# A change to a kernel

A Trainium2 kernel in raw Bass. Each change is traced through the code before it is run; then its result is given, and at the end why.

## The inputs

From the reference program:

~~~python
D_MODEL = 1024
BATCH = 1
SEQ = 1024
DEPTH = 2
N_MIXERS = 2
N_ATTN_LAYERS = (DEPTH + 1) // 2
N_POOL_LAYERS = DEPTH // 2
N_HEADS = 8
HEAD_DIM = D_MODEL // (2 * N_HEADS)
V_DIM = 2 * HEAD_DIM
QK_WIDTH = 2 * N_HEADS * HEAD_DIM
ROT_DIM = HEAD_DIM // 4
ROPE_THETA = 500000.0
Q_BLOCK = 128
SUBLN_EPS = 1e-5
POOL_WINDOWS = (2, 4, 8, 16)
N_POOL_GROUPS = len(POOL_WINDOWS)
POOL_GROUP_DIM = D_MODEL // N_POOL_GROUPS
N_GROUPS = 4
EXPERTS_PER_GROUP = 8
N_EXPERTS = N_GROUPS * EXPERTS_PER_GROUP
TOP_K = 2
D_EXPERT = D_MODEL // 2
MOE_BLOCK = 128
ROUTER_BIAS_SCALE = 0.01
DEEPNORM_ALPHA = (2 * DEPTH) ** 0.25
DEEPNORM_BETA = (8 * DEPTH) ** -0.25
LN_EPS = 1e-5
CHUNK = 64
EPS = 1e-6
ROPE_THETA_2 = 10000.0
RET_HEADS = 4
RET_HEAD_DIM = 64
RET_WIDTH = RET_HEADS * RET_HEAD_DIM
MLA_HEADS = 8
MLA_NOPE = 64
MLA_ROPE = 32
MLA_V = 64
MLA_WIDTH = MLA_HEADS * MLA_V
MLA_Q_RANK = 256
MLA_KV_RANK = 128
GLA_HEADS = 4
GLA_DK = 32
GLA_DV = 64
GLA_KWIDTH = GLA_HEADS * GLA_DK
def setup_inputs(seed=0):
    out = dict(first_inputs(seed))
    for name, value in second_inputs(seed + 1).items():
        if name != "x":
            out[name + "_2"] = value
    return out
def setup_inputs(seed=0):
    import zlib
    import numpy as np
    out = dict(_drawn_inputs(seed))
    spreads = {}
    factors = {'attn_lk1': 3.566,
     'attn_lq2': 4.2,
     'attn_sub_g': 4.379,
     'pool_scale': 6.112,
     'moe_b_grp_router': 6.973,
     'moe_b_exp_router': 5.045,
     'norm_w_2': 6.9,
     'ada_b_2': 2.87,
     'mla_q_norm_2': 8.0,
     'w_uq_2': 2.723,
     'mla_kv_norm_2': 8.0,
     'gla_b_g2_2': 8.0,
     'gla_norm_2': 8.0,
     'final_norm_2': 2.874}
    for name, (base, spread) in spreads.items():
        noise = np.random.default_rng([zlib.crc32(name.encode()), seed]).standard_normal(out[name].shape)
        drawn = base * np.exp(spread * noise) if base else spread * noise
        out[name] = jnp.asarray(drawn.astype(out[name].dtype))
    for name, factor in factors.items():
        out[name] = (out[name] * factor).astype(out[name].dtype)
    return out
~~~

## The kernel

This version passes the check below. Parts that the changes do not touch are left out, as marked.

~~~python
import math
from contextlib import ExitStack
import numpy as np
import concourse.bass as bass
from concourse import mybir
F32 = mybir.dt.float32
I32 = mybir.dt.int32
ALU = mybir.AluOpType
ACT = mybir.ActivationFunctionType
AX = mybir.AxisListType
P = 128
SEQ = 1024
D = 1024
TILES = SEQ // P
KC = D // P
# ... lines 16 to 19 left out
QKV = 3 * D
# ... lines 21 to 26 left out
GROUPS, PER_GROUP = 4, 8
EXPERTS = GROUPS * PER_GROUP
DE = D // 2
OVER = 2 * SEQ // P
BLOCKS = EXPERTS + OVER
BCOLS = BLOCKS + 2
POOL_WINDOWS = (2, 4, 8, 16)
PG = D // len(POOL_WINDOWS)
# ... lines 35 to 47 left out
NCHUNK = 6
CW = IN_COLS // NCHUNK
def constant_parts():
    p = np.arange(P)[:, None]
    c = np.arange(P)[None, :]
    f = np.float32
    parts = {
        "ident": (p == c).astype(f),
        "causal": np.where(c > p, f(NEG), f(0)),
        "chunked": np.where((c >= CH) & (p < CH), f(NEG), f(0)),
        "before": (p < c).astype(f),
        "iota": np.broadcast_to(np.arange(P, dtype=f), (P, P)),
        "token": (p + P * np.arange(TILES)[None, :]).astype(f),
    }
    inv = f(500000.0) ** (-np.arange(0, ROT, 2, dtype=f) / f(ROT))
    ang = np.arange(SEQ, dtype=f)[:, None] * inv[None, :].astype(f)
# ... lines 64 to 72 stand in the diff
    parts["decay"] = (np.exp(lg[None, :, None] * np.abs(i - j)) * scale).reshape(P, -1)
    head = 2 * np.arange(2)[None, :, None] + (np.arange(P) // RD)[:, None, None]
    parts["rqw"] = np.exp(lg[head] * (np.arange(P)[None, None, :] % CH + 1.0)).reshape(P, -1)
    parts["rkw"] = np.exp(lg[None, :] * (CH - 1.0 - np.arange(P)[:, None] % CH)) * scale
    parts["ra"] = np.exp(CH * lg[head[:, :, 0]])
    parts["rbd"] = (p // RD == c // RD).astype(f)
    parts["gbd"] = (p // GDK == np.arange(GH * GDV)[None, :] // GDV).astype(f)
    parts["ghead"] = (p // GDK == np.arange(GH)[None, :]).astype(f)
# ... lines 81 to 86 stand in the diff
    def __enter__(self):
        self.stack = ExitStack()
        self.sems = []
        return self
    def sb(self, name, shape, dt=F32):
        return self.stack.enter_context(self.nc.sbuf_tensor(f"{self.name}_{name}", shape, dt))
    def ps(self, name, shape):
        return self.stack.enter_context(self.nc.psum_tensor(f"{self.name}_{name}", shape, F32))
    def sem(self, name):
        s = self.nc.alloc_semaphore(f"{self.name}_{name}")
        self.sems.append(s)
        return s
    def __exit__(self, *exc):
        self.stack.close()
        if exc[0] is None:
            self.nc.clear_and_free_semaphores(self.sems)
            self.nc.all_engine_barrier()
class Chain:
    def __init__(self, eng, sem, base=0):
        self.eng, self.sem, self.base, self.n = eng, sem, base, 0
    def __call__(self, ins):
        self.n += 1
        ins.then_inc(self.sem, 1)
        return ins
    def wait(self):
        self.eng.wait_ge(self.sem, self.base + self.n)
def rows(ap, i):
    return ap[i * P:(i + 1) * P, :] if isinstance(i, int) else ap[bass.ds(i * P, P), :]
def load_columns(eng, w, src, c, width, ready):
    s = slice(c * width, (c + 1) * width)
    eng.dma_start(w[:, :, s], src[:, s].rearrange("(k p) n -> p k n", p=P)).then_inc(ready, 16)
# ... lines 118 to 120 left out
def phase_qkv(nc, K, x, w_qkv, qkv, y=None):
    with Phase(nc, "qkv") as ph:
# ... lines 123 to 129 left out
        w_in = [ph.sem(f"w_in{c}") for c in range(NCHUNK)]
        x_in, tp_ready, xT_ready = (ph.sem(n) for n in ("x_in", "tp_ready", "xT_ready"))
        acc_ready, row_ready, stored, rope = (ph.sem(n) for n in ("acc_ready", "row_ready", "stored", "rope"))
        rot_done, zero_set, zeroed = ph.sem("rot_done"), ph.sem("zero_set"), ph.sem("zeroed")
        zero = ph.sb("zero", [P, D])
        with nc.Block() as block:
# ... lines 136 to 159 left out
            def _(pe):
                with pe.Fori(0, TILES) as i:
# ... lines 162 to 168 left out
                    for c in range(NCHUNK):
                        pe.wait_ge(w_in[c], 16)
# ... lines 171 to 208 left out
def phase_attention(nc, K, name, q, k, v, out, maps, dk, dv, mask, scale, lam_parts=None, sub_g=None):
# ... lines 210 to 214 left out
    with Phase(nc, name) as ph:
# ... lines 216 to 224 left out
        qk_in, v_in, tp_ready, tp_copied, s_ready, exp_done, bias_ready, a_ready, o_ready, o_done, stored, own = (
            ph.sem(n) for n in ("qk_in", "v_in", "tp_ready", "tp_copied", "s_ready", "exp_done", "bias_ready",
                                "a_ready", "o_ready", "o_done", "stored", "own"))
        out_ready = o_done
        if diff:
            lq = ph.sb("lq", [P, 4, HD])
            lt = ph.sb("lt", [P, 2, HD])
            ls = ph.sb("ls", [P, 4])
# ... lines 233 to 236 left out
            l_in, l_sum, l_exp, ms_ready, rstd_ready, normed = (
                ph.sem(n) for n in ("l_in", "l_sum", "l_exp", "ms_ready", "rstd_ready", "normed"))
            out_ready = normed
        with nc.Block() as block:
            @block.sync
            def _(sp):
# ... lines 243 to 251 left out
                if diff:
                    for n, part in enumerate(lam_parts):
                        sp.dma_start(lq[:, n, :], part.partition_broadcast(P)).then_inc(l_in, 16)
                    sp.dma_start(gsub[:, :], sub_g.partition_broadcast(P)).then_inc(l_in, 16)
# ... lines 256 to 311 left out
            def _(act):
# ... lines 313 to 315 left out
                if diff:
                    act.wait_ge(l_sum, 1)
                    act.activation(ls[:, 2:4], ls[:, 0:2], ACT.Exp).then_inc(l_exp, 1)
                with act.Fori(0, HEADS) as h:
                    g = 0
                    def copy_group(dst, n, rows_):
                        nonlocal g
                        act.wait_ge(tp_ready, G * h + g + 1)
                        act.copy(dst, tp[0:rows_, g % 2, 0:n, :]).then_inc(tp_copied, 1)
# ... lines 325 to 343 left out
            def _(dve):
# ... lines 345 to 347 left out
                if diff:
# ... lines 349 to 354 left out
                    dve.reduce_sum(ls[:, 0:2], lt[:, :, :], axis=AX.X).then_inc(l_sum, 1)
# ... lines 356 to 427 left out
def with_constants(nc, stack, consts, body):
    parts = constant_parts()
    width = sum(a.shape[1] for a in parts.values())
    held = stack.enter_context(nc.sbuf_tensor("constants", [P, width], F32))
    K, at = {}, 0
    for name, a in parts.items():
        K[name] = held[:, at:at + a.shape[1]]
        at += a.shape[1]
    SETTLED.append(nc.alloc_semaphore("settled"))
    with Phase(nc, "load") as ph:
        loaded = ph.sem("loaded")
# ... lines 439 to 444 left out
def diff_attention(nc, K, qkv, lam_parts, sub_g, mix):
    def heads(base, width, ap=None):
        return lambda h: (ap if ap is not None else qkv)[:, bass.ds(h * width + base, width)].rearrange("(t p) c -> p t c", p=P)
    phase_attention(nc, K, "diff", heads(0, VD), heads(D, VD), heads(2 * D, VD), heads(0, VD, mix), 2, HD, VD,
# ... lines 449 to 453 left out
    dve.scalar_tensor_tensor(out[:, :], out[:, :], rstd[:, 0:1], gb[:, 1, :], ALU.mult, ALU.add).then_inc(h_ready, 1)
def layer_norm_steps(dve, ch, r, stats, mv, ms_ready):
    for c in range(2):
        ch(dve.bn_stats(stats[:, c, :], r[:, c * HALF:(c + 1) * HALF]))
    ch.wait()
    settle(dve)
# ... lines 460 to 466 stand in the diff
        wr = ph.sb("wr", [P, KC, NL])
        br = ph.sb("br", [P, NL])
        gb = ph.sb("gb", [P, 2, D])
        xin, res, r, hn = (ph.sb(n, [P, D]) for n in ("x", "res", "r", "hn"))
        xT, hT = ph.sb("xT", [P, KC, P]), ph.sb("hT", [P, KC, P])
# ... lines 472 to 476 left out
        w_in = [ph.sem(f"w_in{c}") for c in range(2)]
        small_in, x_in, res_in, tp_ready, tp_copied, acc_ready, r_ready = (ph.sem(n) for n in (
            "small_in", "x_in", "res_in", "tp_ready", "tp_copied", "acc_ready", "r_ready"))
        ms_ready, rstd_ready, h_ready, lg_ready, lg_done, stored, own = (ph.sem(n) for n in (
            "ms_ready", "rstd_ready", "h_ready", "lg_ready", "lg_done", "stored", "own"))
        with nc.Block() as block:
            @block.sync
            def _(sp):
                sp.dma_start(xin[:, :], mix[0:P, :]).then_inc(x_in, 16)
                for c in range(2):
                    load_columns(sp, w, w_out, c, HALF, w_in[c])
                sp.dma_start(res[:, :], h_in[0:P, :]).then_inc(res_in, 16)
                for n, row in enumerate((g, b)):
                    sp.dma_start(gb[:, n, :], row.partition_broadcast(P)).then_inc(small_in, 16)
                sp.dma_start(wr[:, :, 0:GROUPS], w_gr.rearrange("(k p) n -> p k n", p=P)).then_inc(small_in, 16)
# ... lines 492 to 497 stand in the diff
                    sp.wait_ge(r_ready, 2 * i + 4)
                    sp.dma_start(res[:, :], rows(h_in, i + 1)).then_inc(res_in, 16)
                    sp.wait_ge(h_ready, i + 1)
                    sp.dma_start(rows(h_out, i), hn[:, :]).then_inc(stored, 16)
                turn(0, 2)
                with sp.Fori(1, TILES - 1) as i:
                    turn(i, 4 * i)
                sp.wait_ge(h_ready, TILES)
                sp.dma_start(rows(h_out, TILES - 1), hn[:, :]).then_inc(stored, 16)
                sp.wait_ge(stored, 16 * (TILES + 1))
            @block.tensor
            def _(pe):
                def transposes(src, n):
                    for bnk in range(2):
                        pe.wait_ge(tp_copied, 2 * n + bnk + 1)
                        for k in range(4):
                            last = nc.tensor.transpose(tp[:, bnk, k, :], src[:, (4 * bnk + k) * P:(4 * bnk + k + 1) * P], K["ident"])
                        last.then_inc(tp_ready, 1)
                def product(i, c):
                    pe.wait_ge(w_in[c], 16)
# ... lines 518 to 522 left out
                def route(i, copied):
# ... lines 524 to 545 left out
                pe.wait_ge(small_in, 16 * 6)
# ... lines 547 to 553 left out
            def _(act):
                act.sem_inc(tp_copied, 1)
                act.sem_inc(tp_copied, 1)
                def copies(dst, n):
                    for bnk in range(2):
                        act.wait_ge(tp_ready, 2 * n + bnk + 1)
                        act.copy(dst[:, 4 * bnk:4 * bnk + 4, :], tp[:, bnk, :, :]).then_inc(tp_copied, 1)
# ... lines 561 to 568 left out
            def _(dve):
# ... lines 570 to 585 left out
                def put_logits(i):
                    dve.wait_ge(lg_ready, i + 1)
                    dve.tensor_tensor(logits[:, bass.ds(i, 1), :], lg[:, 0:1, 0:NL], br[:, :].unsqueeze(1), ALU.add).then_inc(lg_done, 1)
                dve.wait_ge(small_in, 16 * 6)
# ... lines 590 to 601 left out
def phase_route(nc, K, name, logits, gates, dest_i, tok_i, blk_i, pairs_i):
    T = TILES
    NL = GROUPS + EXPERTS
    with Phase(nc, name) as ph:
# ... lines 606 to 617 left out
        A = ph.sb("A", [P, T, 2, P])
# ... lines 619 to 627 left out
        own, m_ready, ranked, exp_in, exp_out, ab_ready, tok_ready = (ph.sem(n) for n in (
            "own", "m_ready", "ranked", "exp_in", "exp_out", "ab_ready", "tok_ready"))
        with nc.Block() as block:
# ... lines 631 to 639 left out
                nc.tensor.matmul(pr[:, :, :], K["before"], M[:, :, :], start=True, stop=False)
# ... lines 641 to 649 left out
            def _(dve):
# ... lines 651 to 727 left out
                for t in range(T):
                    for c, (s, b) in enumerate(((s1, b1), (s2, b2))):
                        ch(dve.tensor_scalar(A[:, t, c, :], K["iota"], s[:, t:t + 1], None, ALU.is_equal))
# ... lines 731 to 742 left out
                step(dve.reduce_sum(bexp[:, EXPERTS:BCOLS], over[:, :, :], axis=AX.X))
                step(dve.tensor_copy(bexp[:, 0:EXPERTS], K["iota"][:, 0:EXPERTS]))
                step(dve.tensor_copy(blk_i[:, :], bexp[:, :]))
                ts(sevens[:, :], sevens[:, :], 2.0, ALU.mult)
                ts(sevens[:, :], sevens[:, :], tot[:, 0:1], ALU.is_lt)
                step(dve.reduce_sum(tot[:, 1:2], sevens[:, :], axis=AX.X))
                ts(tot[:, 1:2], tot[:, 1:2], float(EXPERTS // 2), ALU.add)
# ... lines 750 to 760 stand in the diff
        sg, hh = ph.sb("sg", [P, DE]), ph.sb("hh", [P, DE])
        hT = ph.sb("hT", [P, FC, P])
        ysb = ph.sb("y", [P, 2, D])
        tp = ph.ps("tp", [P, 2, 4, P])
        gp, up = ph.ps("gp", [P, HALF]), ph.ps("up", [P, HALF])
        hp = ph.ps("hp", [P, FC, P])
        yp = ph.ps("yp", [P, 2, HALF])
        gu_in = [ph.sem(f"gu_in{u}") for u in range(2)]
        d_in = [ph.sem(f"d_in{u}") for u in range(2)]
        x_in, idx_ready, tp_ready, xT_ready, g_ready, gu_ready, silu_done, h_ready, hp_ready, hT_ready = (
            ph.sem(n) for n in ("x_in", "idx_ready", "tp_ready", "xT_ready", "g_ready", "gu_ready", "silu_done",
                                "h_ready", "hp_ready", "hT_ready"))
        y_ready, y_done = ph.sem("y_ready"), ph.sem("y_done")
        stored = [ph.sem(f"stored{u}") for u in range(2)]
        def pairs(eng):
            return eng.value_load(pairs_i[0:1, 0:1], min_val=EXPERTS // 2, max_val=BLOCKS // 2)
        with nc.Block() as block:
# ... lines 778 to 792 stand in the diff
                def gather(b, u):
                    pool.tensor_copy(idx[:, u, :], tok_i[:, bass.ds(b, 1)] if not isinstance(b, int) else tok_i[:, b:b + 1]).then_inc(idx_ready, 1)
                    pool.wait_ge(idx_ready, b + 1)
                    settle(pool)
                    pool.indirect_dma_start(out=xg[:, u, :], out_offset=None, in_=h,
                                            in_offset=bass.IndirectOffsetOnAxis(ap=idx[:, u, :], axis=0)).then_inc(x_in, 16)
                gather(0, 0)
                with pool.Fori(0, n) as p:
# ... lines 801 to 807 left out
            def _(pe):
# ... lines 809 to 819 left out
                with pe.Fori(0, n) as p:
                    for u in range(2):
                        b = 2 * p + u
                        pe.wait_ge(gu_in[u], 32 * p + 32)
# ... lines 824 to 836 left out
                        pe.wait_ge(d_in[u], 16 * p + 16)
# ... lines 838 to 845 left out
            def _(act):
# ... lines 847 to 854 left out
                with act.Fori(0, n) as p:
                    for u in range(2):
# ... lines 857 to 862 left out
                        act.dma_start(y[bass.ds(b * P, P), :], ysb[:, u, :]).then_inc(stored[u], 16)
# ... lines 864 to 883 left out
def phase_combine(nc, K, name, h, y, gates, dest_i, g, b, out):
    with Phase(nc, name) as ph:
# ... lines 886 to 891 left out
        small_in, idx_ready, scaled, used, ms_ready, rstd_ready, h_ready, own = (
            ph.sem(n) for n in ("small_in", "idx_ready", "scaled", "used", "ms_ready", "rstd_ready", "h_ready", "own"))
        h_in, y_in, stored = ([ph.sem(f"{n}{u}") for u in range(2)] for n in ("h_in", "y_in", "stored"))
        PAIRS = TILES // 2
        with nc.Block() as block:
            @block.sync
            def _(sp):
                def load(i, u):
                    sp.dma_start(hin[:, u, :], rows(h, i)).then_inc(h_in[u], 16)
# ... lines 901 to 905 left out
                for n, row in enumerate((g, b)):
                    sp.dma_start(gb[:, n, :], row.partition_broadcast(P)).then_inc(small_in, 16)
# ... lines 908 to 918 left out
            def _(pool):
                pool.memset(half[:, :], -0.5).then_inc(rstd_ready, 1)
                pool.wait_ge(rstd_ready, 1)
                def gather(i, u):
                    col = slice(i, i + 1) if isinstance(i, int) else bass.ds(i, 1)
                    pool.tensor_copy(idx[:, u, :, :], dest_i[:, :, col]).then_inc(idx_ready, 1)
                    pool.wait_ge(idx_ready, i + 1)
                    settle(pool)
                    for c in range(2):
                        pool.indirect_dma_start(out=yin[:, u, c, :], out_offset=None, in_=y,
                                                in_offset=bass.IndirectOffsetOnAxis(ap=idx[:, u, c, :], axis=0)).then_inc(y_in[u], 16)
# ... lines 930 to 943 left out
            def _(act):
                with act.Fori(0, PAIRS) as p:
                    for u in range(2):
                        i = 2 * p + u
                        act.wait_ge(h_in[u], 16 * p + 16)
# ... lines 949 to 951 left out
            def _(dve):
                dve.wait_ge(small_in, 32)
# ... lines 954 to 956 left out
                with dve.Fori(0, PAIRS) as p:
                    for u in range(2):
# ... lines 959 to 961 left out
                        dve.wait_ge(y_in[u], 32 * p + 32)
                        ch(dve.scalar_tensor_tensor(r[:, u, :], yin[:, u, 0, :], gates[:, 0, bass.ds(i, 1)], r[:, u, :], ALU.mult, ALU.add))
                        ch.wait()
                        dve.scalar_tensor_tensor(r[:, u, :], yin[:, u, 1, :], gates[:, 1, bass.ds(i, 1)], r[:, u, :],
                                                 ALU.mult, ALU.add).then_inc(used, 1)
                        dve.wait_ge(used, i + 1)
# ... lines 968 to 974 stand in the diff
    with Phase(nc, "pool") as ph:
        w = ph.sb("w", [P, KC, D])
        wg = ph.sb("wg", [P, NG, CG, PG])
        lsb = ph.sb("ls", [P, D])
        xin = ph.sb("x", [P, D])
# ... lines 980 to 985 stand in the diff
        up = ph.ps("up", [P, 2, HALF])
        yp = ph.ps("yp", [P, 2, HALF])
        w_in_s, small_in, x_in, tp_ready, tp_copied, u_ready, u_copied, p_ready, y_ready, y_done, stored, own, padded = (
            ph.sem(n) for n in ("w_in", "small_in", "x_in", "tp_ready", "tp_copied", "u_ready", "u_copied", "p_ready",
                                "y_ready", "y_done", "stored", "own", "padded"))
        with nc.Block() as block:
            @block.sync
            def _(sp):
                sp.dma_start(xin[:, :], h[0:P, :]).then_inc(x_in, 16)
                for k in range(KC):
                    sp.dma_start(w[:, k, :], w_in[k * P:(k + 1) * P, :]).then_inc(w_in_s, 16)
# ... lines 997 to 1002 stand in the diff
                for g in range(NG):
                    sp.wait_ge(y_done, 2 + TILES // 2 * (g + 1))
                    sp.dma_start(mix[:, g * PG:(g + 1) * PG].rearrange("(t p) c -> p t c", p=P), ysb[:, :, :]).then_inc(stored, 16)
                sp.wait_ge(stored, 16 * NG)
            @block.tensor
            def _(pe):
                with pe.Fori(0, TILES) as i:
                    pe.wait_ge(x_in, 16 * i + 16)
                    for b in range(2):
                        pe.wait_ge(tp_copied, 2 * i + b + 1)
                        for k in range(4):
# ... lines 1014 to 1020 stand in the diff
                        pe.wait_ge(u_copied, 2 * ct + c + 1)
                        for k in range(KC):
                            last = nc.tensor.matmul(up[:, c, :], w[:, k, ct * P:(ct + 1) * P], hT[:, k, c * HALF:(c + 1) * HALF],
                                                    start=(k == 0), stop=(k == KC - 1))
                        last.then_inc(u_ready, 1)
                def outputs(g):
                    pe.wait_ge(p_ready, CG * (g + 1))
                    for t in range(TILES):
                        if t % 2 == 0:
                            pe.wait_ge(y_done, TILES // 2 * g + t // 2 + 1)
                        for k in range(CG):
                            last = nc.tensor.matmul(yp[:, t // 2 % 2, t % 2 * PG:(t % 2 + 1) * PG], pT[:, k, t * P:(t + 1) * P],
                                                    wg[:, g, k, :], start=(k == 0), stop=(k == CG - 1))
# ... lines 1034 to 1037 left out
                for g in range(NG):
                    if g + 1 < NG:
# ... lines 1040 to 1044 left out
            def _(act):
                act.sem_inc(tp_copied, 2)
                act.sem_inc(u_copied, 2)
                with act.Fori(0, TILES) as i:
                    for b in range(2):
                        act.wait_ge(tp_ready, 2 * i + b + 1)
                        act.activation(hT[:, 4 * b:4 * b + 4, bass.ds(i * P, P)], tp[:, b, :, :], ACT.Copy).then_inc(tp_copied, 1)
                act.wait_ge(padded, 1)
                for ct in range(KC):
                    if ct > 0:
                        act.wait_ge(p_ready, ct)
                    for c in range(2):
                        act.wait_ge(u_ready, 2 * ct + c + 1)
                        act.copy(u[:, PADW + c * HALF:PADW + (c + 1) * HALF], up[:, c, :]).then_inc(u_copied, 1)
            @block.vector
            def _(dve):
                ch = Chain(dve, own)
                ch(dve.memset(s[:, :, 0:PADW], 0.0))
                dve.memset(u[:, 0:PADW], 0.0).then_inc(padded, 1)
                ch.wait()
                dve.wait_ge(padded, 1)
                dve.sem_inc(y_done, 2)
                def window(ct):
                    g = ct // CG
                    dve.wait_ge(u_copied, 2 * ct + 4)
                    src, step, n = u[:, :], 1, 0
                    while step < POOL_WINDOWS[g]:
# ... lines 1072 to 1078 stand in the diff
                    dve.tensor_tensor(pT[:, ct % CG, :], s[:, n % 2, PADW:], u[:, PADW:], ALU.subtract).then_inc(p_ready, 1)
                    dve.wait_ge(p_ready, ct + 1)
                def outputs(g):
                    if g > 0:
                        dve.wait_ge(stored, 16 * g)
                    for t in range(0, TILES, 2):
# ... lines 1085 to 1091 stand in the diff
                    outputs(g)
                    if g + 1 < NG:
                        window(CG * (g + 1))
                        window(CG * (g + 1) + 1)
def phase_modulation(nc, K, name, c, ada_w, ada_b, norm_w, mod):
    with Phase(nc, name) as ph:
        w = ph.sb("w", [P, KC, 3 * D])
        cs = ph.sb("c", [P, KC])
        cb = ph.sb("cb", [P, KC, P])
        bb = ph.sb("bb", [P, 3 * D])
        nw = ph.sb("nw", [P, D])
        acc = ph.ps("acc", [P, NCHUNK, HALF])
        w_in, c_in, b_in, c_ready, c_act, acc_ready, own = (ph.sem(n) for n in (
            "w_in", "c_in", "b_in", "c_ready", "c_act", "acc_ready", "own"))
        with nc.Block() as block:
            @block.sync
            def _(sp):
                with nc.allow_non_contiguous_dma(reason="one column of c"):
                    sp.dma_start(cs[:, :], c.rearrange("o (k p) -> p (o k)", p=P)).then_inc(c_in, 16)
                for k in range(KC):
                    sp.dma_start(w[:, k, :], ada_w[k * P:(k + 1) * P, :]).then_inc(w_in, 16)
                sp.dma_start(bb[:, :], ada_b.partition_broadcast(P)).then_inc(b_in, 16)
                sp.dma_start(nw[:, :], norm_w.partition_broadcast(P)).then_inc(b_in, 16)
                sp.wait_ge(w_in, 16 * KC)
# ... lines 1116 to 1122 left out
            def _(pe):
                pe.wait_ge(c_ready, 1)
                for k in range(KC):
                    pe.wait_ge(w_in, 16 * KC)
# ... lines 1127 to 1145 left out
def phase_angles(nc, K, positions, tabs):
# ... lines 1147 to 1151 left out
    with Phase(nc, "angles") as ph:
# ... lines 1153 to 1156 left out
        p_in, own, r_ready, t_ready = (ph.sem(n) for n in ("p_in", "own", "r_ready", "t_ready"))
# ... lines 1158 to 1191 left out
def phase_project(nc, K, name, x, w_in, q_norm, w_uq, kv_norm, w_ukv, mod, tabs, proj, mq, mk, mkv):
    AB = 3
    with Phase(nc, name) as ph:
# ... lines 1195 to 1211 left out
        w_ready = [ph.sem(f"w_in{c}") for c in range(NCHUNK)]
# ... lines 1213 to 1215 left out
        (small_in, x_in, x_sq, h_step, h_ready, tp_ready, tp_copied, acc_ready, row_copied, ms_ready, lr_ready,
         lat_ready, lt_ready, latT_ready, lp_ready, lp_copied, row_done, row_stored, mla_done, mla_stored, own) = (
            ph.sem(n) for n in names)
        col = {n: row[:, a:b] for n, (a, b) in COLS.items()}
        with nc.Block() as block:
            @block.sync
            def _(sp):
# ... lines 1223 to 1225 left out
                sp.dma_start(ln[:, 0:MQR], q_norm.partition_broadcast(P)).then_inc(small_in, 16)
                sp.dma_start(ln[:, MQR:], kv_norm.partition_broadcast(P)).then_inc(small_in, 16)
                sp.dma_start(wq[:, :, :], w_uq.rearrange("(k p) n -> p k n", p=P)).then_inc(small_in, 16)
                sp.dma_start(wkv[:, :], w_ukv).then_inc(small_in, 16)
# ... lines 1230 to 1235 left out
                def store_mla(i):
                    sp.wait_ge(mla_done, i + 1)
                    for dst, src in ((mq, q_sb), (mk, k_sb), (mkv, kv_sb)):
                        sp.dma_start(rows(dst, i), src[:, :, :].rearrange("p h c -> p (h c)")).then_inc(mla_stored, 16)
# ... lines 1240 to 1281 left out
            def _(pe):
# ... lines 1283 to 1302 left out
                def latents(i):
                    pe.wait_ge(small_in, 64)
# ... lines 1305 to 1334 left out
            def _(act):
# ... lines 1336 to 1355 left out
                def latent_chunks(i):
                    act.wait_ge(mla_stored, 48 * i + 48)
                    for c in range(4):
                        act.wait_ge(lp_ready, 4 * i + c + 1)
                        dst = q_sb if c < 2 else kv_sb
                        n = MH // 2
                        act.copy(dst[:, c % 2 * n:(c % 2 + 1) * n, :],
                                 lp[:, c % 2, 0:n * dst.shape[-1]].rearrange("p (h c) -> p h c", h=n)).then_inc(lp_copied, 1)
# ... lines 1364 to 1386 left out
            def _(dve):
# ... lines 1388 to 1402 left out
                def first_part(i, base):
# ... lines 1404 to 1423 left out
                    dve.wait_ge(small_in, 64)
# ... lines 1425 to 1456 left out
def phase_mix_out(nc, K, name, proj, mla_o, x, w_g2, b_g2, gla_norm, w_out, mod, final_norm, out):
    final = final_norm is not None
    with Phase(nc, name) as ph:
# ... lines 1460 to 1492 left out
        S = {n: ph.sem(n) for n in (
# ... lines 1494 to 1500 left out
        with nc.Block() as block:
            @block.sync
            def _(sp):
# ... lines 1504 to 1521 left out
                sp.dma_start(g2[:, :], w_g2).then_inc(S["small_in"], 16)
                with nc.allow_non_contiguous_dma(reason="one bias per partition"):
                    sp.dma_start(bg[:, :], b_g2.rearrange("o (p a) -> p (o a)", a=1)).then_inc(S["small_in"], 16)
                sp.dma_start(gn[:, :], gla_norm.partition_broadcast(P)).then_inc(S["small_in"], 16)
                if final:
                    sp.dma_start(fn[:, :], final_norm.partition_broadcast(P)).then_inc(S["small_in"], 16)
                for k in range(KC):
                    sp.dma_start(w[:, k, :], w_out[k * P:(k + 1) * P, :]).then_inc(S["w_in"], 16)
# ... lines 1530 to 1540 left out
            def _(pool):
# ... lines 1542 to 1546 left out
                pool.wait_ge(S["small_in"], 64 if final else 48)
# ... lines 1548 to 1570 left out
            def _(pe):
                T, M = nc.tensor.transpose, nc.tensor.matmul
                def open_tile(i):
# ... lines 1574 to 1580 left out
                    pe.wait_ge(S["small_in"], 64 if final else 48)
# ... lines 1582 to 1589 left out
                def mixed_transposes(i):
# ... lines 1591 to 1595 left out
                    pe.wait_ge(S["w_in"], 16 * KC)
# ... lines 1597 to 1651 left out
            def _(act):
# ... lines 1653 to 1666 left out
                def gates(i):
# ... lines 1668 to 1696 left out
            def _(dve):
# ... lines 1698 to 1700 left out
                def residual(i, c):
# ... lines 1702 to 1710 left out
                    if c == 1:
                        ch.wait()
                        if final:
# ... lines 1714 to 1717 left out
                            dve.tensor_scalar(fs[:, 1:2], fs[:, 0:1], 1.0 / D, RMS_EPS, ALU.mult, ALU.add).then_inc(S["fs_ready"], 1)
# ... lines 1719 to 1805 left out
                dve.wait_ge(S["small_in"], 64 if final else 48)
                dve.wait_ge(S["pool_own"], 4)
                tile(0)
                with dve.Fori(1, TILES) as i:
# ... lines 1810 to 1813 left out
def program(nc, A, consts, out):
    def scratch(name, *shape):
        return nc.dram_tensor(f"scratch_{name}", shape, F32, kind="Internal").ap()
    qkv, mix, y = scratch("qkv", SEQ, QKV), scratch("mix", SEQ, D), scratch("y", BLOCKS * P, D)
    h = [scratch(f"h{n}", SEQ, D) for n in range(4)]
    proj, mla_o, x1 = scratch("proj", SEQ, IN_COLS), scratch("mla_o", SEQ, MH * MV), scratch("x1", SEQ, D)
    mq, mk, mkv = scratch("mq", SEQ, MH * MQ), scratch("mk", SEQ, MH * MQ), scratch("mkv", SEQ, MH * (NOPE + MV))
    with ExitStack() as stack:
        def held(name, shape, dt=F32):
            return stack.enter_context(nc.sbuf_tensor(name, shape, dt))
        logits = held("logits", [P, TILES, GROUPS + EXPERTS])
        gates, dest_i = held("gates", [P, 2, TILES]), held("dest_i", [P, 2, TILES], I32)
        tok_i, blk_i, pairs_i = held("tok_i", [P, BCOLS], I32), held("blk_i", [P, BCOLS], I32), held("pairs_i", [P, 1], I32)
# ... lines 1827 to 1845 stand in the diff
            for l in range(2):
                r = slice(l, l + 1)
                phase_modulation(nc, K, f"mod{l}", A["c_2"], A["ada_w_2"][l], A["ada_b_2"][r, :], A["norm_w_2"][r, :], mod)
                phase_project(nc, K, f"project{l}", src, A["w_in_2"][l], A["mla_q_norm_2"][r, :], A["w_uq_2"][l],
                              A["mla_kv_norm_2"][r, :], A["w_ukv_2"][l], mod, tabs, proj, mq, mk, mkv)
                mla_attention(nc, K, f"mla{l}", mq, mk, mkv, mla_o)
                phase_mix_out(nc, K, f"mixout{l}", proj, mla_o, src, A["gla_w_g2_2"][l], A["gla_b_g2_2"][r, :],
                              A["gla_norm_2"][r, :], A["w_out_2"][l], mod,
                              A["final_norm_2"].rearrange("(a n) -> a n", a=1) if l == 1 else None, out[0] if l == 1 else x1)
                src = x1
        with_constants(nc, stack, consts, body)
_INS = ["x", "attn_w_qkv", "attn_w_o", "attn_lq1", "attn_lk1", "attn_lq2", "attn_lk2", "attn_sub_g", "pool_w_in",
        "pool_w_grp", "pool_scale", "pool_w_out", "ln_g", "ln_b", "moe_w_grp_router", "moe_b_grp_router",
        "moe_w_exp_router", "moe_b_exp_router", "moe_w_gate", "moe_w_up", "moe_w_down", "c_2", "positions_2",
        "norm_w_2", "ada_w_2", "ada_b_2", "w_in_2", "mla_q_norm_2", "w_uq_2", "mla_kv_norm_2", "w_ukv_2",
        "gla_w_g2_2", "gla_b_g2_2", "gla_norm_2", "w_out_2", "final_norm_2"]
def kernel(**inputs):
    import concourse.bacc as bacc
    from concourse.bass_utils import run_bass_kernel_spmd
    nc = bacc.Bacc("TRN2", target_bir_lowering=False, num_devices=1)
    arrays, args = {}, {}
    for name in _INS:
        a = np.ascontiguousarray(inputs[name])
        arrays[f"in_{name}_dram"] = a
        args[name] = nc.dram_tensor(f"in_{name}_dram", a.shape, mybir.dt.from_np(a.dtype), kind="ExternalInput").ap()
# ... lines 1871 to 1876 stand in the diff
    return r.results[0]["out_0_dram"]
~~~

## The check

Each version is built for the chip and then run in the instruction-level simulator with its race detector on. The run must end, and the outputs must be finite and agree with the reference within bounds. A version can fail by a data race, a semaphore race, a deadlock, NaN or inf, wrong values, a read of memory that it has not written, or a refusal by the build. The simulator fills memory that was never written with NaN and refuses most reads of bytes that still belong to an earlier tile.

## Change 1, to the kernel above

~~~diff
--- before.py
+++ after.py
@@ -64,9 +64,6 @@
     for name, t in (("rcos", np.cos(ang)), ("rsin", np.sin(ang))):
         parts[name] = t.astype(f).reshape(TILES, P, ROT // 2).transpose(1, 0, 2).reshape(P, -1)
     parts["inv"] = np.broadcast_to(f(10000.0) ** (-np.arange(RD // 2, dtype=f) / f(RD // 2)), (P, RD // 2))
-    t = np.arange(SEQ)
-    parts["invcount"] = np.concatenate(
-        [np.broadcast_to((1.0 / np.minimum(t + 1, w)).astype(f), (P, SEQ)) for w in POOL_WINDOWS], axis=1)
     lg = np.log1p(-np.exp2(-5.0 - np.arange(RH, dtype=f))).astype(np.float64)
     j, i = np.arange(P)[:, None, None] % CH, np.arange(CH)[None, None, :]
     scale = RD ** -0.5
@@ -81,6 +78,9 @@
     parts["scan"] = np.broadcast_to((np.arange(P) % CH != 0).astype(f), (P, P))
     parts["past"] = (np.arange(CH)[None, :] >= p % CH).astype(f)
     return {n: np.ascontiguousarray(a, dtype=f) for n, a in parts.items()}
+def inverse_counts():
+    t = np.arange(SEQ)
+    return np.stack([1.0 / np.minimum(t + 1, w) for w in POOL_WINDOWS]).astype(np.float32).reshape(1, -1)
 class Phase:
     def __init__(self, nc, name):
         self.nc, self.name = nc, name
@@ -460,7 +460,7 @@
     ch(dve.bn_aggr(mv[:, :], stats[:, :, :]))
     ch.wait()
     dve.tensor_scalar(mv[:, 1:2], mv[:, 1:2], LN_EPS, None, ALU.add).then_inc(ms_ready, 1)
-def phase_out_norm(nc, K, name, mix, w_out, h_in, g, b, w_gr, b_gr, w_er, b_er, h_out, logits):
+def phase_out_norm(nc, K, name, mix, w_out, h_in, g, b, w_gr, b_gr, w_er, b_er, h_out, logits, weights=None):
     NL = GROUPS + EXPERTS
     with Phase(nc, name) as ph:
         w = ph.sb("w", [P, KC, D])
@@ -492,6 +492,8 @@
                 sp.dma_start(wr[:, :, GROUPS:NL], w_er.rearrange("(k p) n -> p k n", p=P)).then_inc(small_in, 16)
                 sp.dma_start(br[:, 0:GROUPS], b_gr.partition_broadcast(P)).then_inc(small_in, 16)
                 sp.dma_start(br[:, GROUPS:NL], b_er.partition_broadcast(P)).then_inc(small_in, 16)
+                if weights is not None:
+                    weights.load_first(sp)
                 def turn(i, transposed):
                     sp.wait_ge(tp_ready, transposed)
                     sp.dma_start(xin[:, :], rows(mix, i + 1)).then_inc(x_in, 16)
@@ -750,11 +752,29 @@
                 step(dve.tensor_copy(pairs_i[:, :], tot[:, 1:2]))
                 dve.wait_ge(tok_ready, 1)
                 step(dve.tensor_copy(tok_i[:, :], pt[:, :]))
-def phase_experts(nc, K, name, h, w_gate, w_up, w_down, tok_i, blk_i, pairs_i, y):
+class ExpertWeights(Phase):
+    def __init__(self, nc, name, w_gate, w_up, w_down):
+        super().__init__(nc, name)
+        self.sources = (w_gate, w_up), w_down
+    def __enter__(self):
+        super().__enter__()
+        self.wg, self.wu = self.sb("wg", [P, 2, KC, DE]), self.sb("wu", [P, 2, KC, DE])
+        self.wd = self.sb("wd", [P, 2, DE // P, D])
+        self.gu_in, self.d_in = ([self.sem(f"{n}{u}") for u in range(2)] for n in ("gu_in", "d_in"))
+        return self
+    def load_gate_up(self, sp, e, u):
+        for src, dst in zip(self.sources[0], (self.wg, self.wu)):
+            sp.dma_start(dst[:, u, :, :], src[bass.ds(e, 1), :, :].rearrange("o (k p) n -> p (o k) n", p=P)).then_inc(self.gu_in[u], 16)
+    def load_down(self, sp, e, u):
+        sp.dma_start(self.wd[:, u, :, :], self.sources[1][bass.ds(e, 1), :, :].rearrange("o (k p) n -> p (o k) n", p=P)).then_inc(self.d_in[u], 16)
+    def load_first(self, sp):
+        for u in range(2):
+            self.load_gate_up(sp, u, u)
+            self.load_down(sp, u, u)
+def phase_experts(nc, K, name, h, weights, tok_i, blk_i, pairs_i, y):
     FC = DE // P
     with Phase(nc, name) as ph:
-        wg, wu = ph.sb("wg", [P, 2, KC, DE]), ph.sb("wu", [P, 2, KC, DE])
-        wd = ph.sb("wd", [P, 2, FC, D])
+        wg, wu, wd, gu_in, d_in = weights.wg, weights.wu, weights.wd, weights.gu_in, weights.d_in
         idx = ph.sb("idx", [P, 2, 1], I32)
         xg = ph.sb("xg", [P, 2, D])
         xT = ph.sb("xT", [P, KC, P])
@@ -778,15 +798,14 @@
             @block.sync
             def _(sp):
                 n = pairs(sp)
-                with sp.Fori(0, n) as p:
+                with sp.Fori(1, n) as p:
                     for u in range(2):
                         b = 2 * p + u
                         e = sp.value_load(blk_i[0:1, bass.ds(b, 1)], min_val=0, max_val=EXPERTS - 1)
                         sp.wait_ge(gu_ready, b + 1)
-                        for src, dst in ((w_gate, wg), (w_up, wu)):
-                            sp.dma_start(dst[:, u, :, :], src[bass.ds(e, 1), :, :].rearrange("o (k p) n -> p (o k) n", p=P)).then_inc(gu_in[u], 16)
+                        weights.load_gate_up(sp, e, u)
                         sp.wait_ge(y_ready, 2 * b + 2)
-                        sp.dma_start(wd[:, u, :, :], w_down[bass.ds(e, 1), :, :].rearrange("o (k p) n -> p (o k) n", p=P)).then_inc(d_in[u], 16)
+                        weights.load_down(sp, e, u)
             @block.gpsimd
             def _(pool):
                 n = pairs(pool)
@@ -968,7 +987,7 @@
                         layer_norm_steps(dve, ch, r[:, u], stats[:, u], mv[:, u], ms_ready)
                         dve.wait_ge(stored[u], 16 * p + 16)
                         affine(dve, ch, r[:, u], mv[:, u], gb, rstd[:, u], rstd_ready, i, hn[:, u], h_ready)
-def phase_pool(nc, K, h, w_in, w_grp, ls, mix):
+def phase_pool(nc, K, h, w_in, w_grp, ls, counts, mix):
     PADW = 16
     NG = len(POOL_WINDOWS)
     CG = PG // P
@@ -980,6 +999,7 @@
         hT = ph.sb("hT", [P, KC, SEQ])
         u = ph.sb("u", [P, PADW + SEQ])
         s = ph.sb("s", [P, 2, PADW + SEQ])
+        inv_count = ph.sb("inv_count", [P, NG, SEQ])
         pT = ph.sb("pT", [P, CG, SEQ])
         ysb = ph.sb("y", [P, TILES, PG])
         tp = ph.ps("tp", [P, 2, 4, P])
@@ -997,6 +1017,7 @@
                 for g in range(NG):
                     sp.dma_start(wg[:, g, :, :], w_grp[g].rearrange("(k p) n -> p k n", p=P)).then_inc(small_in, 16)
                 sp.dma_start(lsb[:, :], ls.partition_broadcast(P)).then_inc(small_in, 16)
+                sp.dma_start(inv_count[:, :, :], counts.partition_broadcast(P)).then_inc(small_in, 16)
                 with sp.Fori(0, TILES - 1) as i:
                     sp.wait_ge(tp_ready, 2 * i + 2)
                     sp.dma_start(xin[:, :], rows(h, i + 1)).then_inc(x_in, 16)
@@ -1014,7 +1035,7 @@
                             last = nc.tensor.transpose(tp[:, b, k, :], xin[:, (4 * b + k) * P:(4 * b + k + 1) * P], K["ident"])
                         last.then_inc(tp_ready, 1)
                 pe.wait_ge(w_in_s, 16 * KC)
-                pe.wait_ge(small_in, 16 * (NG + 1))
+                pe.wait_ge(small_in, 16 * (NG + 2))
                 pe.wait_ge(tp_copied, 2 + 2 * TILES)
                 def channels(ct):
                     for c in range(2):
@@ -1072,7 +1093,7 @@
                         ch(dve.tensor_tensor(s[:, n % 2, PADW:], src[:, PADW:], src[:, PADW - step:PADW + SEQ - step], ALU.add))
                         ch.wait()
                         src, step, n = s[:, n % 2, :], 2 * step, n + 1
-                    ch(dve.tensor_tensor(s[:, n % 2, PADW:], src[:, PADW:], K["invcount"][:, g * SEQ:(g + 1) * SEQ], ALU.mult))
+                    ch(dve.tensor_tensor(s[:, n % 2, PADW:], src[:, PADW:], inv_count[:, g, :], ALU.mult))
                     ch.wait()
                     if ct % CG == 0 and g > 0:
                         dve.wait_ge(y_ready, TILES // 2 * g)
@@ -1085,7 +1106,7 @@
                         dve.wait_ge(y_ready, TILES // 2 * g + t // 2 + 1)
                         dve.tensor_tensor(ysb[:, t:t + 2, :], yp[:, t // 2 % 2, :].rearrange("p (a c) -> p a c", a=2),
                                           lsb[:, g * PG:(g + 1) * PG].unsqueeze(1).to_broadcast([P, 2, PG]), ALU.mult).then_inc(y_done, 1)
-                dve.wait_ge(small_in, 16 * (NG + 1))
+                dve.wait_ge(small_in, 16 * (NG + 2))
                 window(0)
                 window(1)
                 for g in range(NG):
@@ -1827,19 +1848,19 @@
         mod, tabs = held("mod", [P, 3, D]), held("tabs", [P, 2, TILES, RD // 2])
         def moe_layer(K, l, mix_w, h_in, h_mid, h_out):
             r = slice(l, l + 1)
-            phase_out_norm(nc, K, f"out{l}", mix, mix_w, h_in, A["ln_g"][l, 0:1, :], A["ln_b"][l, 0:1, :],
-                           A["moe_w_grp_router"][l], A["moe_b_grp_router"][r, :], A["moe_w_exp_router"][l],
-                           A["moe_b_exp_router"][r, :], h_mid, logits)
-            phase_route(nc, K, f"route{l}", logits, gates, dest_i, tok_i, blk_i, pairs_i)
-            phase_experts(nc, K, f"experts{l}", h_mid, A["moe_w_gate"][l], A["moe_w_up"][l], A["moe_w_down"][l],
-                          tok_i, blk_i, pairs_i, y)
+            with ExpertWeights(nc, f"weights{l}", A["moe_w_gate"][l], A["moe_w_up"][l], A["moe_w_down"][l]) as weights:
+                phase_out_norm(nc, K, f"out{l}", mix, mix_w, h_in, A["ln_g"][l, 0:1, :], A["ln_b"][l, 0:1, :],
+                               A["moe_w_grp_router"][l], A["moe_b_grp_router"][r, :], A["moe_w_exp_router"][l],
+                               A["moe_b_exp_router"][r, :], h_mid, logits, weights)
+                phase_route(nc, K, f"route{l}", logits, gates, dest_i, tok_i, blk_i, pairs_i)
+                phase_experts(nc, K, f"experts{l}", h_mid, weights, tok_i, blk_i, pairs_i, y)
             phase_combine(nc, K, f"combine{l}", h_mid, y, gates, dest_i, A["ln_g"][l, 1:2, :], A["ln_b"][l, 1:2, :], h_out)
         def body(K):
             x = A["x"][0]
             phase_qkv(nc, K, x, A["attn_w_qkv"][0], qkv, y)
             diff_attention(nc, K, qkv, [A[f"attn_{n}"] for n in ("lq1", "lk1", "lq2", "lk2")], A["attn_sub_g"], mix)
             moe_layer(K, 0, A["attn_w_o"][0], x, h[0], h[1])
-            phase_pool(nc, K, h[1], A["pool_w_in"][0], A["pool_w_grp"][0], A["pool_scale"], mix)
+            phase_pool(nc, K, h[1], A["pool_w_in"][0], A["pool_w_grp"][0], A["pool_scale"], A["inverse_counts"], mix)
             moe_layer(K, 1, A["pool_w_out"][0], h[1], h[2], h[3])
             phase_angles(nc, K, A["positions_2"], tabs)
             src = h[3]
@@ -1871,6 +1892,8 @@
     packed = np.concatenate(list(constant_parts().values()), axis=1)
     arrays["consts_dram"] = packed
     consts = nc.dram_tensor("consts_dram", packed.shape, F32, kind="ExternalInput").ap()
+    arrays["counts_dram"] = inverse_counts()
+    args["inverse_counts"] = nc.dram_tensor("counts_dram", arrays["counts_dram"].shape, F32, kind="ExternalInput").ap()
     out = nc.dram_tensor("out_0_dram", (1, SEQ, D), F32, kind="ExternalOutput").ap()
     program(nc, args, consts, out)
     r = run_bass_kernel_spmd(nc, [arrays], core_ids=[0])
~~~

### Trace

1. The diff, hunk by hunk.
 - `constant_parts` loses `invcount`, which was 4 x 1024 fp32 columns of the resident `constants` tensor.
 - `inverse_counts()` is new and returns a (1, 4096) fp32 array.
 - `phase_out_norm` takes `weights`; its sync queue calls `weights.load_first(sp)` after the bias loads and before `turn`.
 - `ExpertWeights(Phase)` is new: `wg`, `wu`, `wd`, `gu_in[2]`, `d_in[2]` and three load methods.
 - `phase_experts` borrows these, and its sync loop becomes `sp.Fori(1, n)`.
 - `phase_pool` takes `counts`, adds `inv_count` [P, 4, 1024], one DMA on `small_in`, two waits at `16 * (NG + 2)` and a new operand in `window`.
 - `moe_layer` wraps three phases in the `with`; `kernel` adds the DRAM input `counts_dram`.

2. Does anything still use the removed constant? `K["invcount"]` had one printed reader, in `window`, now replaced. `parts`, the packed array and `width` all derive from the same dictionary, so columns and slices shift together. The removed local `t` is not used by `lg`, `j`, `i` or `scale` after it.

3. Values of the counts. The old text computed `(1.0 / np.minimum(t + 1, w)).astype(f)` per window, concatenated in window order. The new text stacks the same rows and casts, then reshapes to (1, 4096), so element g*1024 + t is 1/min(t+1, w_g). `inv_count[:, g, :]` reads that row. The values are identical.

4. The operand of the counts DMA. `counts.partition_broadcast(P)` comes from a (1, 4096) array, while the destination is [128, 4, 1024]. Other broadcasts, such as `lsb[:, :]` from `ls`, have a flat free dimension on both sides, and `store_mla` flattens its source explicitly with `"p h c -> p (h c)"`. Is the unequal split refused? The destination row is 4096 contiguous elements, and the source row is 4096 contiguous elements with a repeated partition, so counts and order agree: 128 x 4096 on both sides. The Trainium skill permits a repeating source and requires only that a destination element is named once. Whether the builder demands equal shapes rather than equal element counts is not printed; this stays a residual risk of a build refusal.

5. `small_in` in the pool phase. Increments: 4 from `wg` for g = 0..3, 1 from `lsb`, 1 from `inv_count`, giving 6 x 16 = 96. Both the PE and the DVE wait for 16*(4+2) = 96, the full total, so no partial completion can satisfy it. The DVE wait stands before `window(0)`, the first reader. The multiply takes `src[:, PADW:]` of 1024 columns, `inv_count[:, 0, :]` of 1024 and an SBUF output, all from partition 0: legal, and the inputs start in one quadrant.

6. Space. `wg` is 2*8*512*4 = 32 KiB, `wu` 32 KiB, `wd` 2*4*1024*4 = 32 KiB: 96 KiB now live through out_norm and route as well. Printed out_norm buffers: `w` 32, `gb` 8, four rows 16, `xT` and `hT` 8, routers about 1.3, so about 65 KiB. The held tensors are about 15 KiB (`mod` 12), and the constants seen are about 8 KiB. The sum is near 185 KiB, and the unprinted buffers on lines 472 to 476 have over 20 KiB to the usable 208. Route's largest printed buffer is `A`, 8 KiB. Experts keeps the same total minus 16 KiB. Pool gains 16 KiB and the constants lose 16. PSUM is untouched.

7. Which experts do the first two slots hold? `load_first` uses e = u for u = 0, 1. Route writes `bexp[:, 0:EXPERTS]` from `K["iota"][:, 0:EXPERTS]` and copies it to `blk_i`, so blocks 0 and 1 belong to experts 0 and 1 whatever the input. The prefetch is data-independent and correct. `bass.ds(0, 1)` receives a Python integer; a slice of start 0 and length 1 results.

8. Expert loop by hand. First pair, p = 0: the PE waits `gu_in[u] >= 32` and `d_in[u] >= 16`; `load_first` gave two 16s and one 16 per u. Next, p = 1, u = 0, b = 2: sync waits `gu_ready >= 3`, loads slot 0 and `gu_in[0]` goes to 64, which the PE awaits as 32*1+32. In the old loop b = 0 waited for `gu_ready >= 1` before any block could run, so initial increments exist on an unprinted line and are not touched. With two initial increments, 3 means block 0 has finished with its gate and up slot, as before. `y_ready >= 2*2+2 = 6` likewise follows block 0's two increments over an initial 4. Middle, p = 8, b = 16: waits 17 and 34, `gu_in[0]` reaches 288 = 32*8+32. Last, p = n-1: `gu_in` reaches 32n, and the PE waits exactly that. `pairs` has a minimum of 16, so the loop from 1 is never empty.

9. Can two pairs' loads fill one wait? The Trainium skill warns that two DMAs sharing a semaphore can meet a wait early. The p = 1 load is issued only after `gu_ready` shows block u done, and that block's matmuls follow the PE's wait for the full 32. The two DMAs of one pair share a semaphore but the wait needs both.

10. Loads in flight across phases. `load_first` is issued in out_norm, and no wait there is on `gu_in` or `d_in`. At out_norm's exit, are its semaphores cleared beneath it? `clear_and_free_semaphores(self.sems)` handles only that phase's list; `gu_in` and `d_in` sit in the `ExpertWeights` list. The destination stays allocated, because the inner phases close their own stacks and the outer one closes after experts. Route therefore cannot receive those bytes.

11. Bytes before the first load. The outer phase opens after attention or pool ended, whose stores are waited (`sp.wait_ge(stored, 16 * NG)` in pool) and whose exit has `all_engine_barrier()`. Thus no old reader of those bytes remains. For l = 1, `weights0` has been cleared after experts0, whose PE consumed every increment, with a barrier following; names differ by the layer number.

12. Out_norm's own counts. `small_in` still receives 2 + 2 + 2 = 6 increments and is awaited at 96; the six weight DMAs use other semaphores. Placed before `turn(0, 2)`, they wait on nothing, so they delay but cannot block the sync queue.

13. Weighing. The counts, slots, lifetimes and first experts agree. The riskiest new access is the prefetch into `wg`, `wu`, `wd` during out_norm, closed by the PE's `gu_in[u] >= 32 * p + 32` and `d_in[u] >= 16 * p + 16` and the separate semaphore list. The remaining doubt is the broadcast DMA's differing shape, which would show as a build refusal. The forecast is a pass.

Verdict before the run: it passes the check (chance of passing: 77 in 100).

### Result

The version deadlocked.

~~~text
DeadlockException: Deadlock detected!
simulate(): machine quiescent with 5 timeline(s) still parked — deadlock:
  The program has branches, so an instruction said to be still to come may never run.
  Core 0: PE is stuck at I-9417 (FusedRegOps, just before kernel.py:846): experts0_gu_in0 (Sem105) is 0 and must be >= 32. Nothing found on this core adds to it under that name.
  Core 0: PL is stuck at I-9413 (FusedRegOps, just before kernel.py:813): experts0_tp_ready (Sem111) is 2 and must be >= 4. PE I-2160 (Matmult, kernel.py:833) would add 1, but comes 22 instructions after I-9417, where PE is stuck; 3 more instructions would add to it.
  Core 0: DVE is stuck at I-2359 (RegisterAlu, just before kernel.py:896): experts0_silu_done (Sem115) is 0 and must be >= 1. ACT I-2277 (Activation, kernel.py:879) would add 1, but comes 2 instructions after I-2276, where ACT is stuck; 1 more instruction would add to it.
  Core 0: ACT is stuck at I-2276 (EventSemaphore, just before kernel.py:879): experts0_g_ready (Sem113) is 0 and must be >= 1. PE I-2143 (Matmult, kernel.py:846) would add 1, but comes 9 instructions after I-9417, where PE is stuck; 1 more instruction would add to it.
  Core 0: SP is stuck at I-9403 (FusedRegOps, just before kernel.py:767): experts0_gu_ready (Sem114) is 2 and must be >= 3. PE I-2151 (Matmult, kernel.py:849) would add 1, but comes 17 instructions after I-9417, where PE is stuck; 1 more instruction would add to it.
~~~

## Trying a fix

The message has PE waiting for `experts0_gu_in0` at 0 to reach 32, and nothing on the core adds to it. `phase_experts` first binds `gu_in, d_in` to the lists of `weights`, but the old lines `gu_in = [ph.sem(f"gu_in{u}") for u in range(2)]` and the one for `d_in` still follow and rebind both names. The loads increment `self.gu_in` and `self.d_in`, so 16 + 16 = 32 arrives at another semaphore and PE waits in vain at p = 0. SP then stays at `gu_ready` 2 of 3, and PL, ACT and DVE wait behind PE. The change set this off by leaving the old ones beneath the added binding. A repair must make waits and increments name the same semaphores. Deleting both old lines does so, and keeps `load_first` countable before this phase opens.

~~~diff
--- before.py
+++ after.py
@@ -786,6 +786,4 @@
         hp = ph.ps("hp", [P, FC, P])
         yp = ph.ps("yp", [P, 2, HALF])
-        gu_in = [ph.sem(f"gu_in{u}") for u in range(2)]
-        d_in = [ph.sem(f"d_in{u}") for u in range(2)]
         x_in, idx_ready, tp_ready, xT_ready, g_ready, gu_ready, silu_done, h_ready, hp_ready, hT_ready = (
             ph.sem(n) for n in ("x_in", "idx_ready", "tp_ready", "xT_ready", "g_ready", "gu_ready", "silu_done",
~~~

PE now waits on the semaphores that the loads raise: 32 and 16 from `load_first` for each slot, then 32p + 32 and 16p + 16. Deleting `d_in` too prevents the next deadlock at `d_in[u]`. No space is added and four semaphores per layer disappear. The build got through, but the deadlock in layer 0 hid everything later, above all the counts DMA with its differing shape and the clearing of the outer semaphores. Both look sound, so a pass is likely. Chance of passing: 88 in 100.

The patched version passed the check.

The run confirms that removing the two rebinding lines ends the deadlock, and that the later phases, the counts broadcast among them, now pass the simulator's check; the patched version was not run on a chip. The patch cures the fault: waits and loads share their semaphores. It adds no wait and gives up neither the early loads nor any other part of the change. The `d_in` deletion was not tested alone.

## Why change 1 failed

The deciding rule comes from the code: in Python the later assignment to a name wins, and a wait can be met only by increments on its own semaphore. Before the change, the same local lists `gu_in` and `d_in` served both sides: the sync loop of `phase_experts` raised them and the PE waited on them. A chip would hang too; the Trainium skill's page "Debugging Trainium Hangs" lists an unsatisfiable set of semaphore waits among the usual causes.

The trace in hindsight. Step 8 went wrong. It stated "`load_first` gave two 16s and one 16 per u" and matched that to the PE's `gu_in[u]`, assuming one object behind both names. Steps 9 and 13 rest on the same assumption, and so does step 1's "`phase_experts` borrows these" as far as the two semaphore lists go. Step 10 holds, since the DMAs' semaphores do sit in the `ExpertWeights` list. Following each name from the unpacking line down to the wait would have shown the second assignment.

Step 11's claim that the PE consumed every increment fails likewise: in the failing version no printed wait reads the `ExpertWeights` semaphores. In the patched version the PE's waits do.

Step 8 also took `gu_ready` at 3 to mean that block 0 has finished with its gate and up slot, from an inferred initial 2; the message's value of 2 with the PE stuck at its first wait on `gu_in[0]` bears that out. Step 4's doubt was unfounded: the build accepted the broadcast, and the patched version passed with it.

To carry over. When semaphores move into another object and are unpacked into local names, read on from the unpacking line to the wait for a surviving assignment to the same names, and check that each wait and its increments reach one semaphore.
